# A change to a kernel

A Trainium2 kernel in raw Bass. Each change is traced through the code before it is run; then its result is given, and at the end why.

## The inputs

From the reference program:

~~~python
D_MODEL = 1024
BATCH = 1
SEQ = 256
DEPTH = 2
CTX_LEN = 256
GRID_W = 64
DIFF_HEADS = 4
DIFF_HD = 64
DIFF_VD = 2 * DIFF_HD
MLA_HEADS = 8
MLA_NOPE = 64
MLA_ROPE = 32
MLA_VD = 64
MLA_Q_RANK = 384
MLA_KV_RANK = 256
FOURIER_GROUPS = 4
FOURIER_GROUP_DIM = 128
N_BRANCHES = 3
D_FF = 2816
Q_BLOCK = 128
ROPE_BASE = 10000.0
RMS_EPS = 1e-6
N_MOD = 9
DIFF_Q_W = DIFF_HEADS * 2 * DIFF_HD
DIFF_V_W = DIFF_HEADS * DIFF_VD
FOURIER_W = FOURIER_GROUPS * FOURIER_GROUP_DIM
MLA_OUT_W = MLA_HEADS * MLA_VD
IN_SIZES = (DIFF_Q_W, DIFF_Q_W, DIFF_V_W, MLA_Q_RANK, MLA_KV_RANK, MLA_ROPE, FOURIER_W, N_BRANCHES * D_MODEL)
IN_WIDTH = sum(IN_SIZES)
kernel_name = 'hybrid_diff_mla_fourier_macaron_dit'
_drawn_inputs = setup_inputs
def setup_inputs(seed: int = 0) -> dict:
    key = jax.random.key(seed)
    ks = jax.random.split(key, 24)
    def nrm(k, shape, s):
        return jax.random.normal(k, shape, jnp.float32) * s
    def gain(k, shape):
        return 1.0 + 0.02 * jax.random.normal(k, shape, jnp.float32)
    return {
        'x': nrm(ks[0], (BATCH, SEQ, D_MODEL), 1.0),
        'c': nrm(ks[1], (BATCH, D_MODEL), 1.0),
        'ctx': nrm(ks[2], (BATCH, CTX_LEN, D_MODEL), 1.0),
        'c_ctx': nrm(ks[3], (D_MODEL,), 1.0),
        'ada_w': nrm(ks[4], (DEPTH, D_MODEL, N_MOD * D_MODEL), 0.5 * D_MODEL ** -0.5),
        'ada_b': nrm(ks[5], (DEPTH, N_MOD * D_MODEL), 0.02),
        'norm_g': gain(ks[6], (DEPTH, 3, D_MODEL)),
        'ffn_w_in': nrm(ks[7], (DEPTH, 2, D_MODEL, 2 * D_FF), D_MODEL ** -0.5),
        'ffn_w_out': nrm(ks[8], (DEPTH, 2, D_FF, D_MODEL), D_FF ** -0.5),
        'w_in': nrm(ks[9], (DEPTH, D_MODEL, IN_WIDTH), D_MODEL ** -0.5),
        'diff_lambda': nrm(ks[10], (DEPTH, 4, DIFF_HD), 0.1),
        'diff_subln_g': gain(ks[11], (DEPTH, DIFF_VD)),
        'mla_q_norm_g': gain(ks[12], (DEPTH, MLA_Q_RANK)),
        'mla_w_uq': nrm(ks[13], (DEPTH, MLA_Q_RANK, MLA_HEADS * (MLA_NOPE + MLA_ROPE)), MLA_Q_RANK ** -0.5),
        'mla_kv_norm_g': gain(ks[14], (DEPTH, MLA_KV_RANK)),
        'mla_w_ukv': nrm(ks[15], (DEPTH, MLA_KV_RANK, MLA_HEADS * (MLA_NOPE + MLA_VD)), MLA_KV_RANK ** -0.5),
        'w_branch_diff': nrm(ks[16], (DEPTH, DIFF_V_W, D_MODEL), DIFF_V_W ** -0.5),
        'w_branch_mla': nrm(ks[17], (DEPTH, MLA_OUT_W, D_MODEL), MLA_OUT_W ** -0.5),
        'w_branch_fourier': nrm(ks[18], (DEPTH, FOURIER_W, D_MODEL), FOURIER_W ** -0.5),
        'w_out': nrm(ks[19], (DEPTH, D_MODEL, D_MODEL), D_MODEL ** -0.5),
        'final_norm_g': gain(ks[20], (D_MODEL,)),
    }
def setup_inputs(seed=0):
    import zlib
    import numpy as np
    out = dict(_drawn_inputs(seed))
    spreads = {}
    factors = {'norm_g': 6.937,
     'diff_lambda': 8.0,
     'diff_subln_g': 8.0,
     'mla_q_norm_g': 8.0,
     'mla_w_uq': 2.765,
     'mla_kv_norm_g': 8.0,
     'final_norm_g': 2.957}
    for name, (base, spread) in spreads.items():
        noise = np.random.default_rng([zlib.crc32(name.encode()), seed]).standard_normal(out[name].shape)
        drawn = base * np.exp(spread * noise) if base else spread * noise
        out[name] = __import__('jax').numpy.asarray(drawn.astype(out[name].dtype))
    for name, factor in factors.items():
        out[name] = (out[name] * factor).astype(out[name].dtype)
    return out
~~~

## The kernel

This version passes the check below. Parts that the changes do not touch are left out, as marked.

~~~python
import math
from contextlib import ExitStack, nullcontext
import concourse.bass as bass
from concourse import mybir
import numpy as np
F32 = mybir.dt.float32
F32R = mybir.dt.float32r
ACT = mybir.ActivationFunctionType
ALU = mybir.AluOpType
AX_X = mybir.AxisListType.X
ds = bass.ds
P = 128
D_MODEL, SEQ, CTX_LEN, DEPTH, GRID_W = 1024, 256, 256, 2, 64
TOK = CTX_LEN + SEQ
DC = D_MODEL // P
# ... lines 16 to 19 left out
MLA_HEADS, MLA_NOPE, MLA_ROPE, MLA_VD = 8, 64, 32, 64
MLA_QD = MLA_NOPE + MLA_ROPE
Q_RANK, KV_RANK = 384, 256
QC, KVC = Q_RANK // P, KV_RANK // P
# ... lines 24 to 32 left out
MODT = N_MOD * DC
CTX, LAT = slice(0, CTX_LEN), slice(CTX_LEN, TOK)
S_X, S_C = 0, 1
# ... lines 36 to 43 stand in the diff
    c = dict(u=0, q=0, f=0, a=0, g=0, d=0, f_all=0)
    marks, units = {}, []
    def mark(name, **k):
        marks[name] = dict(c, **k)
    def add(kind, n, w, job=True):
        for _ in range(n):
            units.append((kind, w))
        c["u"] += n
        c["q"] += n if job else 0
# ... lines 53 to 62 left out
        for part, nf in enumerate(F_HALVES):
# ... lines 64 to 81 left out
    for l in range(DEPTH):
        last = l == DEPTH - 1
        ffn(l, 0, [6, 5] if not last else [6, 3])
        mark(("pre", l, 1), ada=l == 0)
        pair("proj", l == 0)
        mark(("qkv", l))
# ... lines 88 to 98 stand in the diff
        mark(("merge", l))
        add("merge", DC * NB, (1024, 512))
        c["g"] += DC * NB
# ... lines 102 to 110 left out
def build(nc, A):
    M = MARKS
    with ExitStack() as ctx:
        def sb(name, shape, dt=F32):
            return ctx.enter_context(nc.sbuf_tensor(name, shape, dt))
        def sem(name):
            return ctx.enter_context(nc.semaphore(name))
        x = sb("x_res", [P, DC, TOK])
        xnh = sb("xn_hi", [P, DC, TOK], F32R)
        xnl = sb("xn_lo", [P, DC, TOK], F32R)
# ... lines 121 to 127 stand in the diff
        cz = sb("c_split", [P, DC, 76], F32R)
        ident = sb("ident", [P, P])
        ones = sb("ones", [P, 2])
        eps = sb("eps", [P, 1])
        ada_rows = sb("ada_rows", [72, 256])
# ... lines 133 to 139 stand in the diff
        gsub = sb("gain_sub", [P, DEPTH])
        gq = sb("gain_q", [P, DEPTH * QC])
        gkv = sb("gain_kv", [P, DEPTH * KVC])
# ... lines 143 to 155 left out
        ps = ctx.enter_context(nc.psum_tensor("ps", [P, 8, 512], F32))
        B_ADA, B_T, B_ST, B_RB = 4, 5, 6, 7
        B_TR, B_O, B_S = 6, 7, 4
        SA, SB, SC, SD = (S[:, 2048 * k:2048 * (k + 1)] for k in range(4))
        def v(ap, pat, **k):
            return ap.rearrange(pat, **k)
# ... lines 162 to 170 left out
        Vt = v(SB, "p (t n) -> p t n", t=4)
        Kf = v(SC, "p (h n) -> p h n", h=4)
        Pd = v(SC, "p (b m n) -> p b m n", b=2, m=2)
# ... lines 174 to 180 stand in the diff
        YFh, YFl = (v(R[:, a:a + 2048], "p (c n) -> p c n", c=4) for a in (8192, 10240))
        Kh, Kl = YMh, YMl
# ... lines 183 to 197 stand in the diff
        out_y = v(SC, "p (m n) -> p m n", m=DC)
        raw_loaded = [sem(f"raw_loaded{k}") for k in range(RAW)]
        c_loaded = sem("c_loaded")
        x_loaded = sem("x_loaded")
        consts_loaded = sem("consts_loaded")
# ... lines 203 to 206 left out
        half_used = sem("half_used")
        psum_free = sem("psum_free")
# ... lines 209 to 229 left out
        rot_done = sem("rot_done")
        rot_used = sem("rot_used")
        part_hi = sem("part_hi")
        part_lo = sem("part_lo")
        qhi_ready = sem("qhi_ready")
        q_ready = sem("q_ready")
        qk_done = sem("qk_done")
# ... lines 237 to 243 left out
        ab_done = sem("ab_done")
        ab_ready = sem("ab_ready")
        yf_done = sem("yf_done")
# ... lines 247 to 254 stand in the diff
        phase_end = {e: sem(f"phase_end_{e}") for e in ("pe", "act", "dve", "pool")}
        block = ctx.enter_context(nc.Block())
        def streams(both):
            return [(CTX, S_C), (LAT, S_X)] if both else [(LAT, S_X)]
        def width(both):
            return slice(0, TOK) if both else LAT
        def phase_wall(eng, me, walls):
            eng.drain().then_inc(phase_end[me], 1)
# ... lines 263 to 285 left out
        def item_list(l, heads):
            items, pairs = [], []
            for h in range(heads):
                for cols, nk in [(LAT, TOK)] + ([(CTX, CTX_LEN)] if l < DEPTH - 1 else []):
                    for t in range(2):
# ... lines 291 to 296 stand in the diff
        def _(sp):
            at = {k: 0 for k in KINDS}
            W = (1024, 1024)
            def load_units(u0, body, n=1):
                per = {k: sum(b[0] == k for b in body) for k, _ in body}
                assert n == 1 or (len(body) % RAW == 0 and u0 >= RAW)
                with loop(sp, n) as i:
                    seen = dict.fromkeys(per, 0)
                    for j, (kind, w) in enumerate(body):
                        u, nth = u0 + j, at[kind] + seen[kind]
                        seen[kind] += 1
                        slot = u % RAW
                        if u >= RAW:
                            sp.wait_ge(split_ready, 2 * (u - RAW) + 2 + i * (2 * len(body)))
                        src = A[kind][nth] if n == 1 else \
                            A[kind][ds(i * per[kind] + nth, 1)].rearrange("a p n -> p (a n)")
                        if w[0] == w[1]:
                            dst = raw[:, slot, :, 0:w[0]]
                            src = src.rearrange("p (h n) -> p h n", h=2)
                        else:
                            dst = raw[:, slot].rearrange("p h n -> p (h n)")[:, 0:w[0] + w[1]]
                        sp.dma_start(dst, src).then_inc(raw_loaded[slot], 16)
                for k in per:
                    at[k] += per[k] * n
            sp.dma_start(vec[:], A["vec"]).then_inc(c_loaded, 16)
            sp.dma_start(adab[:], A["ada_b"]).then_inc(c_loaded, 16)
            load_units(0, [("ada", W)] * 2)
            sp.dma_start(x[:, :, CTX], A["ctxT"]).then_inc(x_loaded, 16)
            sp.dma_start(x[:, :, LAT], A["xT"]).then_inc(x_loaded, 16)
            load_units(2, [("ada", W)] * 2)
# ... lines 327 to 333 stand in the diff
                m = M[("pre", l, k)]
                load_units(m["u"], [("ada", W)] * (2 * m["ada"]) + [(kind, W)] * 2)
# ... lines 336 to 341 left out
            for l in range(DEPTH):
                load_ffn(l, 0)
                load_pair(l, 1, "proj")
                load_units(M[("qkv", l)]["u"], [("proj", W)] * 4)
# ... lines 346 to 353 stand in the diff
                sp.dma_start(SD[:, 0:1280], A["dft"]).then_inc(tables_loaded, 16)
                load_units(M[("merge", l)]["u"], [("merge", (1024, 512))] * 12, 2)
                load_units(M[("wout", l)]["u"], [("wout", (512, 512))] * 4, DC // 4)
                load_ffn(l, 1)
            sp.wait_ge(y_ready, Y_TOTAL)
            sp.dma_start(A["out"], out_y).then_inc(out_stored, 16)
            sp.wait_ge(out_stored, 16)
        @block.tensor
        def _(pe):
            walls, done = [0], dict(norm=0, group=0, chunk=0, item=0, pair=0, rot=0, part=0, head=0,
                                    qf=0, four=0, wout=0)
            def half(u, h, i=0, per=0):
                pe.wait_ge(split_ready, 2 * u + h + 1 + i * (2 * per))
            def pair_free(q, i=0, per=0):
                pe.wait_ge(psum_free, FREE + q - 1 + i * per)
                return 2 * (q % 2)
# ... lines 370 to 377 left out
            def feature_tile(u, h, out, k0, nk, first, last, hi, lo, cols, n=P):
                for kk in range(nk):
                    ins = product(out, wtile(u, h, kk, n), hi[:, k0 + kk, cols], lo[:, k0 + kk, cols],
                                  first and kk == 0, last and kk == nk - 1)
                return ins
# ... lines 383 to 402 left out
            def norm(groups):
# ... lines 404 to 413 left out
                for sums, cols, nch in groups:
                    pe.wait_ge(rb_used, FREE + done["group"] - 1)
                    bank = (B_RB, B_ADA)[done["group"] % 2]
# ... lines 417 to 453 left out
            def ffn(l, k):
                both = l < DEPTH - 1 or k == 0
                cols = width(both)
                for part, nf in enumerate(F_HALVES):
                    for u0, q0, f0, a0, body, n in up_runs(l, k, part):
                        per, jobs = len(body), body.count("up")
                        with loop(pe, n) as i:
                            j = 0
                            for p, kind in enumerate(body):
# ... lines 463 to 467 left out
                                for h in range(2):
                                    half(u, h, i, per)
                                    feature_tile(u, h, ps[:, b + h, cols], 0, DC, True, True, xnh, xnl, cols
                                                 ).then_inc(half_used, 1)
# ... lines 472 to 475 left out
                    pe.wait_ge(h_ready, FREE + m["f"] - 1)
                    with loop(pe, DC // 4) as i:
                        for j in range(4):
                            u = m["u"] + j
                            b = pair_free(m["q"] + j, i, 4)
                            for h in range(2):
                                half(u, h, i, 4)
                                for kk in range(nf // 2):
                                    c = h * (nf // 2) + kk
                                    if c == nf - 1:
                                        pe.wait_ge(h_ready, FREE + m["f"])
# ... lines 487 to 499 stand in the diff
                half(u, 1)
                for t in range(TOK // P):
                    rows = slice(t * P, (t + 1) * P)
# ... lines 503 to 512 left out
                ins.then_inc(half_used, 2)
            def rotate(bank, off, table, src):
                n = src.shape[0]
                done["rot"] += 1
                nc.tensor.matmul(ps[0:n, bank, off:off + SEQ], table, src, start=True, stop=True
                                 ).then_inc(rot_done, 1)
# ... lines 519 to 531 left out
            def diff_attention(l):
                items, pairs = item_list(l, DIFF_HEADS)
                a0, g0 = done["item"], done["pair"]
                for t in range(len(items) + 3):
                    if t < len(items):
                        h, g, _, col, nk = items[t]
                        if t == 0 or items[t - 1][0] != h:
                            pe.wait_ge(q_ready, done["head"] + h + 1)
                        if a0 + t >= 2:
                            pe.wait_ge(exp_done, a0 + t - 1)
# ... lines 542 to 547 left out
                        ins.then_inc(qk_done, 1)
                    if 0 <= t - 2 < len(items):
                        transposes(a0 + t - 2, items[t - 2][4], Pd[:, t % 2, 0])
                    if t >= 3 and items[t - 3][2] == 1:
                        h, g, _, _, nk = items[t - 3]
                        outputs(a0 + t - 3, g0 + g, nk, slice(0, P), slice(h * P, (h + 1) * P))
# ... lines 554 to 576 stand in the diff
                        q_hi, q_lo = (MQ[0:MLA_QD, h % 2, z, col:col + P] for z in range(2))
                        out = ps[:, B_S + t % 2, 0:nk]
                        nc.tensor.matmul(out, q_hi, MKh[0:MLA_QD, 0:nk], start=True, stop=False)
                        nc.tensor.matmul(out, q_lo, MKh[0:MLA_QD, 0:nk], start=False, stop=False)
                        nc.tensor.matmul(out, q_hi, MKl[0:MLA_QD, 0:nk], start=False, stop=True).then_inc(qk_done, 1)
                    if 0 <= t - 2 < len(items):
                        transposes(a0 + t - 2, items[t - 2][4], Pm[:, t % 2])
                    if t >= 3 and items[t - 3][2] == 1:
# ... lines 585 to 594 stand in the diff
            def fourier(l):
                m = M[("four", l)]
# ... lines 597 to 599 left out
                pe.wait_ge(psum_free, FREE + m["q"] + 2)
# ... lines 601 to 631 left out
            for l in range(DEPTH):
# ... lines 633 to 643 left out
                pe.wait_ge(psum_free, FREE + q + 2)
                pe.wait_ge(tables_loaded, 16 * (2 * l + 1))
                pe.wait_ge(mods_ready, m["a"])
                for c in range(8):
                    if c >= 2:
                        pe.wait_ge(rot_used, ROPES * l + c - 1)
# ... lines 650 to 653 left out
                pe.wait_ge(part_lo, PARTS * l + 5)
                norm([(head_squares(h), width(both), 1) for h in range(DIFF_HEADS)])
                phase_wall(pe, "pe", walls)
                m = M[("latent", l)]
# ... lines 658 to 666 stand in the diff
                pe.wait_ge(ylo_ready, FREE_NX + done["chunk"])
                m = M[("mla", l)]
# ... lines 669 to 677 left out
                with loop(pe, 2) as i:
                    for j in range(12):
# ... lines 680 to 682 left out
                        feature_tile(u, 0, ps[:, b, cols], 0, DC, True, True, xnh, xnl, cols).then_inc(half_used, 1)
                        half(u, 1, i, 12)
                        feature_tile(u, 1, ps[:, b + 1, cols], 0, 4, True, True, yh, yl, cols).then_inc(half_used, 1)
# ... lines 686 to 702 left out
        def _(act):
            walls, done = [0], dict(norm=0, y=0, item=0, pair=0, four=0, chain=0)
            def link(ins):
                done["chain"] += 1
                ins.then_inc(act_chain, 1)
                act.wait_ge(act_chain, done["chain"])
            def round_half(u, h, i=0, per=0, n=1):
                if u >= len(UNITS):
                    return
                w = ahead(u, per, n)[h]
                if h == 0:
                    act.wait_ge(raw_loaded[u % RAW], 16 * (u // RAW + 1) + i * (16 * per // RAW))
                if 2 * u + h >= 4:
                    act.wait_ge(half_used, 2 * u + h - 3 + i * (2 * per))
                nc.scalar.copy(wh[:, u % 2, h, 0:w], raw[:, u % RAW, h, 0:w]).then_inc(hi_ready, 1)
            def round_unit(u, i=0, per=0, n=1):
                for h in range(2):
                    round_half(u, h, i, per, n)
            def used(u, h, i=0, per=0):
                act.wait_ge(half_used, 2 * u + h + 1 + i * (2 * per))
# ... lines 723 to 811 left out
            def scores_exp(a, banks, dst, scale, nk):
                act.wait_ge(negmax_ready, a + 1)
                if a >= 2:
                    act.wait_ge(tr_done, a - 1)
                for m, bank in enumerate(banks):
                    ins = nc.scalar.activation(dst[m][:, 0:nk], ps[:, bank, 0:nk], ACT.Exp, bias=nm[:, a % 2, m:m + 1],
                                               scale=scale, accum_out=sm[:, a % 2, m:m + 1])
                ins.then_inc(exp_done, 1)
# ... lines 820 to 825 left out
            def diff_q(l, h):
# ... lines 827 to 830 left out
                nc.scalar.copy(QM[64:P, h % 2, 1, 0, cols], Qf[64:P, h, cols]).then_inc(qhi_ready, 1)
            def diff_attention(l):
                items, pairs = item_list(l, DIFF_HEADS)
                a0, g0 = done["item"], done["pair"]
                diff_q(l, 0)
                for t in range(len(items) + 2):
                    if t < len(items):
                        h, g, _, col, nk = items[t]
# ... lines 839 to 842 left out
                    if t >= 2:
                        h, g, tq, _, nk = items[t - 2]
                        copy_transposed(a0 + t - 2, g0 + g, tq, nk)
                done["item"] += len(items)
                done["pair"] += len(pairs)
            def mla_qk(l, h):
# ... lines 849 to 880 stand in the diff
            link(nc.scalar.activation(vsil[:], vec[:], ACT.Silu))
            act.wait_ge(dve_chain, 1)
# ... lines 883 to 885 left out
            for a in range(4):
# ... lines 887 to 891 left out
                if a:
                    for c in range(4 * a - 4, min(4 * a, DC)):
                        act.wait_ge(acc_ready, FREE + c - 1)
# ... lines 895 to 897 left out
            for l in range(DEPTH):
# ... lines 899 to 907 left out
                for c in range(4):
                    act.wait_ge(rot_used, ROPES * l + 5 + c)
                    nc.scalar.copy(Kh[:, c, :], Kf[:, c, :]).then_inc(part_hi, 1)
# ... lines 911 to 917 left out
                for j in range(3):
                    round_unit(u + 2 + j)
                norm([(cols, Q_RANK), (slice(0, TOK), KV_RANK)],
# ... lines 921 to 927 stand in the diff
                mla_attention(l)
                phase_wall(act, "act", walls)
                for c in range(4):
                    nc.scalar.copy(YMh[:, c, cols], YM[:, c, cols]).then_inc(part_hi, 1)
# ... lines 932 to 966 left out
        def _(pool):
            walls, done = [0], dict(norm=0, chunk=0, chain=0)
            def link(ins):
                done["chain"] += 1
                ins.then_inc(pool_chain, 1)
                pool.wait_ge(pool_chain, done["chain"])
# ... lines 973 to 1033 left out
        def _(dve):
            walls, done = [0], dict(norm=0, group=0, chunk=0, item=0, pair=0, part=0, head=0, qhead=0, four=0,
                                    chain=0, rot=0, qf=0, y=0)
            def link(ins):
                done["chain"] += 1
                ins.then_inc(dve_chain, 1)
                dve.wait_ge(dve_chain, done["chain"])
            def split_half(u, h, i=0, per=0, n=1):
                if u >= len(UNITS):
                    return
                w = ahead(u, per, n)[h]
                dve.wait_ge(hi_ready, 2 * u + h + 1 + i * (2 * per))
                nc.vector.tensor_tensor(wl[:, u % 2, h, 0:w], raw[:, u % RAW, h, 0:w],
                                        wh[:, u % 2, h, 0:w].bitcast(F32), ALU.subtract).then_inc(split_ready, 1)
            def split_unit(u, i=0, per=0, n=1):
                for h in range(2):
                    split_half(u, h, i, per, n)
            def used(u, h, i=0, per=0):
                dve.wait_ge(half_used, 2 * u + h + 1 + i * (2 * per))
# ... lines 1053 to 1190 left out
            def evacuate(q, copies):
                for dst, src in copies[:-1]:
                    nc.vector.tensor_copy(dst, src)
                nc.vector.tensor_copy(*copies[-1]).then_inc(psum_free, 1)
# ... lines 1195 to 1198 left out
            def rope(rows, src, rot, table, tmp, signal):
                done["rot"] += 1
                dve.wait_ge(rot_done, done["rot"])
                nc.vector.tensor_tensor(tmp, rot, table[rows, 1, :], ALU.mult)
                link(nc.vector.tensor_tensor(src, src, table[rows, 0, :], ALU.mult))
                nc.vector.tensor_tensor(src, src, tmp, ALU.add).then_inc(*signal)
            def negmax(a, banks, scale, nk):
                dve.wait_ge(qk_done, a + 1)
                n = len(banks)
                for m, bank in enumerate(banks):
                    ins = nc.vector.reduce_max(mx[:, a % 2, m:m + 1], ps[:, bank, 0:nk], AX_X)
                link(ins)
                nc.vector.tensor_scalar(nm[:, a % 2, 0:n], mx[:, a % 2, 0:n], -scale, None, ALU.mult
                                        ).then_inc(negmax_ready, 1)
# ... lines 1213 to 1230 left out
            def diff_q(l, h):
# ... lines 1232 to 1237 left out
                ins.then_inc(q_ready, 1)
            def diff_attention(l):
                items, pairs = item_list(l, DIFF_HEADS)
                a0, g0 = done["item"], done["pair"]
                diff_q(l, 0)
                for t in range(len(items) + 3):
                    if t < len(items):
                        h, g, _, col, nk = items[t]
# ... lines 1246 to 1249 left out
                        diff_weights(a0 + t - 1, l, t - 1, items[t - 1][4])
                    if t >= 3 and items[t - 3][2] == 1:
                        h, g = items[t - 3][:2]
# ... lines 1253 to 1320 stand in the diff
                for n, c in enumerate(chunks):
                    o = dst if n == 0 else tmp
                    link(nc.vector.tensor_tensor(o, c, c, ALU.mult))
# ... lines 1324 to 1326 left out
            nc.vector.memset(rs[:], 0.0).then_inc(psum_free, FREE)
            nc.vector.memset(sd[:], 0.0).then_inc(h_ready, FREE)
            nc.vector.memset(mx[:], 0.0).then_inc(rb_used, FREE)
            nc.vector.memset(nlam[:], 0.0).then_inc(merge_ready, FREE)
# ... lines 1331 to 1335 left out
            dve.wait_ge(c_loaded, 32)
            for a in range(4):
# ... lines 1338 to 1344 stand in the diff
                link(nc.vector.tensor_tensor(lamt[:, l], lam4[:, l, :, 0], lam4[:, l, :, 1], ALU.mult))
            link(nc.vector.tensor_reduce(lamp[:], lamt, axis=AX_X, op=ALU.add))
# ... lines 1347 to 1352 left out
            for l in range(DEPTH):
# ... lines 1354 to 1370 left out
                for c in range(8):
                    src = (Qf if c < 4 else Kf)[:, c % 4, LAT]
                    rope(slice(0, P), src, ps[:, 4 + c % 2, 0:SEQ], rope_d, SD[:, 256 * (c % 2):256 * (c % 2) + 256],
                         (rot_used, 1))
                    if c >= 4:
                        done["part"] += 1
                        dve.wait_ge(part_hi, done["part"])
                        nc.vector.tensor_tensor(Kl[:, c - 4, :], Kf[:, c - 4, :], Kh[:, c - 4, :].bitcast(F32),
                                                ALU.subtract).then_inc(part_lo, 1)
# ... lines 1380 to 1386 left out
                ins.then_inc(part_lo, 1)
# ... lines 1388 to 1392 left out
                for j in range(3):
                    split_unit(u + 2 + j)
# ... lines 1395 to 1406 stand in the diff
                norm([(cols, [(CQ[:, c, :], [(cols, gq[:, l * QC + c:l * QC + c + 1], None)])
                              for c in range(QC)]),
# ... lines 1409 to 1418 stand in the diff
                    values(m["u"] + j, m["q"] + j, 256 * j)
                mla_attention(l)
                phase_wall(dve, "dve", walls)
                for c in range(4):
                    done["part"] += 1
                    dve.wait_ge(part_hi, done["part"])
                    nc.vector.tensor_tensor(YMl[:, c, cols], YM[:, c, cols], YMh[:, c, cols].bitcast(F32),
                                            ALU.subtract).then_inc(part_lo, 1)
# ... lines 1427 to 1440 left out
                with loop(dve, 2) as i:
                    for j in range(12):
# ... lines 1443 to 1450 left out
                        if b == 0:
                            nc.vector.tensor_tensor(dst, s_, y_, ALU.mult).then_inc(psum_free, 1)
                        else:
                            dve.wait_ge(merge_ready, FREE + n_add)
                            nc.vector.tensor_tensor(prod[:, b - 1, cols], s_, y_, ALU.mult).then_inc(psum_free, 1)
                            dve.wait_ge(psum_free, FREE + q + 1 + i * 12)
                            dve.wait_ge(merge_ready, FREE + n_add + b - 1)
                            nc.vector.tensor_tensor(dst, dst, prod[:, b - 1, cols], ALU.add).then_inc(merge_ready, 1)
# ... lines 1459 to 1465 left out
    return nc
def _rows(w):
# ... lines 1468 to 1473 stand in the diff
        freqs = np.power(np.float32(ROPE_BASE), -np.arange(nf, dtype=np.float32) / nf)
        t = np.arange(SEQ)
        ar = (t // GRID_W).astype(np.float32)[:, None] * freqs
        ac = (t % GRID_W).astype(np.float32)[:, None] * freqs
        ang = np.concatenate([ar, ar, ac, ac], -1).T
        return np.stack([np.cos(ang), np.sin(ang)], 1).astype(np.float32)
    def rotation(n, dim, first):
        r, q = np.zeros((n, n), np.float32), dim // 4
        for base in range(first, n, dim):
            for m in range(dim):
                if (m // q) % 2 == 0:
                    r[base + m + q, base + m] = -1.0
                else:
                    r[base + m - q, base + m] = 1.0
# ... lines 1488 to 1494 stand in the diff
    s = (SEQ * P) ** -0.5
# ... lines 1496 to 1502 stand in the diff
        out[kind].append(np.concatenate([h.reshape(P, -1) for h in halves], 1))
    for l in range(DEPTH):
# ... lines 1505 to 1521 left out
            tiles(c)
        for c in (0, 256):
# ... lines 1524 to 1530 stand in the diff
        wkv = _rows(I["mla_w_ukv"][l]).reshape(P, KVC, MLA_HEADS, P)
# ... lines 1532 to 1538 stand in the diff
        for m in range(0, D_MODEL, P):
            for b in range(NB):
# ... lines 1541 to 1544 left out
def kernel(**inputs):
# ... lines 1546 to 1548 left out
    I = {k: _np.asarray(v_) for k, v_ in inputs.items()}
# ... lines 1550 to 1562 left out
    A = {k[3:]: nc.dram_tensor(k, v_.shape, F32, kind="ExternalInput").ap() for k, v_ in arrays.items()}
    A["out"] = nc.dram_tensor("out", (P, DC, SEQ), F32, kind="ExternalOutput").ap()
# ... lines 1565 to 1568 left out
~~~

## The check

Each version is built for the chip and then run in the instruction-level simulator with its race detector on. The run must end, and the outputs must be finite and agree with the reference within bounds. A version can fail by a data race, a semaphore race, a deadlock, NaN or inf, wrong values, a read of memory that it has not written, or a refusal by the build. The simulator fills memory that was never written with NaN and refuses most reads of bytes that still belong to an earlier tile.

## Change 1, to the kernel above

~~~diff
--- before.py
+++ after.py
@@ -36,8 +36,8 @@
 FREE = 2
 FREE_NX = 4
 WALLS = 8
-ROPES = 9
-PARTS = 11
+ROPES = 8
+PARTS = 12
 DVE_LAM = 1 + DEPTH + 1
 Y_TOTAL = DEPTH * (3 * DC + DIFF_HEADS + QC + KVC) + DC
 def unit_plan():
@@ -88,11 +88,11 @@
         add("proj", 4, (1024, 1024))
         mark(("latent", l))
         add("proj", 2, (1024, 1024))
-        add("kr", 1, (1024, 768))
+        add("kr", 1, (1024, 1024))
         mark(("mla", l))
         add("kvv", 2, (256, 256))
         for _ in range(4):
-            add("uq", 1, (QC * MLA_QD, QC * MLA_QD))
+            add("uq", 1, (QC * P, QC * P))
             add("kvk", 1, (256, 256))
         mark(("four", l))
         add("proj", 2, (1024, 1024))
@@ -121,7 +121,7 @@
         raw = sb("w_raw", [P, RAW, 2, H])
         wh = sb("w_hi", [P, 2, 2, H], F32R)
         wl = sb("w_lo", [P, 2, 2, H], F32R)
-        R = sb("split_scratch", [P, 12288], F32R)
+        R = sb("split_scratch", [P, 13312], F32R)
         S = sb("scratch", [P, 8192])
         mods = sb("mods", [P, 2, DEPTH * MODT])
         adab = sb("ada_bias", [P, DEPTH * MODT])
@@ -133,7 +133,6 @@
         ada_sum = sb("ada_sum", [P, 8])
         rope_d = sb("rope_d", [P, 2, SEQ])
         rope_m = sb("rope_m", [P, 2, SEQ])
-        kr = sb("k_rope", [MLA_QD, TOK])
         rope_t = sb("rope_tmp", [P, SEQ])
         gains = sb("gains", [P, DEPTH * 3 * DC])
         gfin = sb("gain_final", [P, DC])
@@ -174,7 +173,6 @@
         WT = v(SD, "p (b k n) -> p b k n", b=2, k=4)
         CQ = v(S[:, 4096 + 1024:4096 + 1024 + 2560], "p (c n) -> p c n", c=5)
         Pm = v(SC[:, 0:1024], "p (b n) -> p b n", b=2)
-        QF = v(SC[:, 1024:2048], "p (b n) -> p b n", b=2)
         YM = v(SA, "p (c n) -> p c n", c=4)
         YDh, YDl = (v(R[:, a:a + 2048], "p (c n) -> p c n", c=4) for a in (0, 2048))
         YMh, YMl = (v(R[:, a:a + 2048], "p (c n) -> p c n", c=4) for a in (4096, 6144))
@@ -183,15 +181,16 @@
         QM = v(R[:, 8192:12288], "p (b m z n) -> p b m z n", b=2, m=2, z=2)
         CNh, CNl = (v(R[:, a:a + 1536], "p (c n) -> p c n", c=3) for a in (4096, 5632))
         CKh, CKl = (v(R[:, a:a + 1024], "p (c n) -> p c n", c=2) for a in (7168, 8192))
-        MKh, MKl = R[:, 9216:9728], R[:, 9728:10240]
+        MK = [(R[:, 9216:9728], R[:, 9728:10240]),
+              (R[:, 12288:12800], R[:, 12800:13312])]
         MQ = v(R[:, 10240:12288], "p (b z n) -> p b z n", b=2, z=2)
+        kr = SB[0:MLA_QD, 1536:2048]
         Ff = v(SC, "p (g n) -> p g n", g=4)
         AB = v(SB[:, 0:1024], "p (b t n) -> p b t n", b=2, t=2)
         DFT_D = SD[:, 0:256]
         DFT_C = v(SD[:, 256:768], "p (t n) -> p t n", t=2)
         DFT_S = v(SD[:, 768:1280], "p (t n) -> p t n", t=2)
         ROT_D = SD[:, 1280:1408]
-        ROT_M = sb("rope_rot_m", [MLA_QD, MLA_QD])
         MG = v(S[:, 4096:8192], "p (m n) -> p m n", m=DC)
         sig = v(SA[:, 0:1024], "p (b n) -> p b n", b=2)
         prod = v(SA[:, 1024:2048], "p (b n) -> p b n", b=2)
@@ -247,8 +246,7 @@
         yf_hi = sem("yf_hi")
         yf_ready = sem("yf_ready")
         nt_ready = sem("nt_ready")
-        qf_ready = sem("qf_ready")
-        mpair_ready = sem("mpair_ready")
+        mq_ready = sem("mq_ready")
         dve_chain = sem("dve_chain")
         act_chain = sem("act_chain")
         pool_chain = sem("pool_chain")
@@ -291,6 +289,12 @@
                         items.append((h, len(pairs), t, cols.start + t * P, nk))
                     pairs.append((h, cols, nk))
             return items, pairs
+        def mla_extras(l, t):
+            per = 2 * len(item_list(l, 1)[0])
+            i, s = divmod(t, per)
+            head = 2 * i + 1 if s == per // 8 else 2 * i + 2 if s == 6 * per // 8 else None
+            halves = [(i + 1, p) for p in range(4) if s == per * (2 + p) // 8 and i + 1 < MLA_HEADS // 2]
+            return (head if head is not None and head < MLA_HEADS else None), halves
         def head_squares(h):
             return SC[:, 512 * h:512 * (h + 1)]
         @block.sync
@@ -327,7 +331,7 @@
             for dst, src in ((gains[:], A["norm_g"]),
                              (gfin[:], A["final_g"]), (gsub[:], A["sub_g"]), (gq[:], A["q_g"]),
                              (gkv[:], A["kv_g"]), (rope_d[:], A["rope_d"]), (rope_m[:], A["rope_m"]),
-                             (ROT_M[:], A["rot_m"]), (SD[:, 0:512], A["lam"])):
+                             (SD[:, 0:512], A["lam"])):
                 sp.dma_start(dst, src).then_inc(consts_loaded, 16)
             load_units(4, [("ada", W)] * 4)
             def load_pair(l, k, kind):
@@ -346,8 +350,8 @@
                 for e in phase_end:
                     sp.wait_ge(phase_end[e], WALLS * l + 1)
                 sp.dma_start(ROT_D, A["rot_d"]).then_inc(tables_loaded, 16)
-                load_units(M[("latent", l)]["u"], [("proj", W)] * 2 + [("kr", (1024, 768))]
-                           + [("kvv", (256, 256))] * 2 + [("uq", (QC * MLA_QD,) * 2), ("kvk", (256, 256))] * 4)
+                load_units(M[("latent", l)]["u"], [("proj", W)] * 2 + [("kr", W)]
+                           + [("kvv", (256, 256))] * 2 + [("uq", (QC * P,) * 2), ("kvk", (256, 256))] * 4)
                 load_units(M[("four", l)]["u"], [("proj", W)] * 2)
                 for e in phase_end:
                     sp.wait_ge(phase_end[e], WALLS * l + 6)
@@ -487,13 +491,11 @@
                                     ins = product(ps[:, b, cols], wtile(u, h, kk), hh[:, c, cols], hl[:, c, cols],
                                                   c == 0, c == nf - 1)
                                 ins.then_inc(half_used, 1)
-            def proj(u, q, cols0, cols1=None, n1=P, k=DC, n=P, hi=(xnh, xnh), lo=(xnl, xnl)):
+            def proj(u, q, cols0, cols1=None):
                 b = pair_free(q)
                 for h, cols in ((0, cols0), (1, cols1 or cols0)):
-                    w = n if h == 0 or n != P else n1
                     half(u, h)
-                    feature_tile(u, h, ps[0:w, b + h, cols], 0, k, True, True, hi[h], lo[h], cols, w
-                                 ).then_inc(half_used, 1)
+                    feature_tile(u, h, ps[:, b + h, cols], 0, DC, True, True, xnh, xnl, cols).then_inc(half_used, 1)
             def proj_tokens(u, q, k, hi, lo):
                 b = pair_free(q)
                 half(u, 0)
@@ -554,23 +556,25 @@
                 done["item"] += len(items)
                 done["pair"] += len(pairs)
                 done["head"] += DIFF_HEADS
-            def mla_units(l, i):
+            def mla_half(l, i, p):
                 m = M[("mla", l)]
-                cols = width(l < DEPTH - 1)
                 u, q = m["u"] + 2 + 2 * i, m["q"] + 2 + 2 * i
-                proj(u, q, cols, k=QC, n=MLA_QD, hi=(CNh, CNh), lo=(CNl, CNl))
-                proj(u + 1, q + 1, slice(0, TOK), k=KVC, hi=(CKh, CKh), lo=(CKl, CKl))
-                done["qf"] += 1
-                pe.wait_ge(qf_ready, done["qf"])
-                for j in range(2):
-                    rotate(2 * (q % 2) + j, 0, ROT_M[:], QF[0:MLA_QD, j, LAT])
+                h = p % 2
+                if p < 2:
+                    b, cols, k, hi, lo = pair_free(q), width(l < DEPTH - 1), QC, CNh, CNl
+                else:
+                    b, cols, k, hi, lo = pair_free(q + 1), slice(0, TOK), KVC, CKh, CKl
+                half(u + p // 2, h)
+                feature_tile(u + p // 2, h, ps[:, b + h, cols], 0, k, True, True, hi, lo, cols).then_inc(half_used, 1)
             def mla_attention(l):
                 items, pairs = item_list(l, MLA_HEADS)
                 a0, g0 = done["item"], done["pair"]
-                mla_units(l, 0)
+                for p in range(4):
+                    mla_half(l, 0, p)
                 for t in range(len(items) + 3):
                     if t < len(items):
                         h, g, _, col, nk = items[t]
+                        MKh, MKl = MK[h % 2]
                         if t == 0 or items[t - 1][0] != h:
                             pe.wait_ge(q_ready, done["head"] + h + 1)
                         pe.wait_ge(exp_done, a0 + t - 1)
@@ -585,10 +589,9 @@
                         h, g, _, _, nk = items[t - 3]
                         outputs(a0 + t - 3, g0 + g, nk, slice(64 * (h % 2), 64 * (h % 2) + 64),
                                 slice(h * MLA_VD, (h + 1) * MLA_VD))
-                    if 0 < t < len(items):
-                        h = items[t][0]
-                        if h % 2 and items[t - 1][0] != h and h < MLA_HEADS - 1:
-                            mla_units(l, h // 2 + 1)
+                    if t < len(items):
+                        for i, p in mla_extras(l, t)[1]:
+                            mla_half(l, i, p)
                 done["item"] += len(items)
                 done["pair"] += len(pairs)
                 done["head"] += MLA_HEADS
@@ -658,9 +661,7 @@
                 u, q = m["u"], m["q"]
                 proj(u, q, width(both))
                 proj(u + 1, q + 1, width(both), slice(0, TOK))
-                proj(u + 2, q + 2, slice(0, TOK), n1=MLA_QD)
-                pe.wait_ge(psum_free, FREE + q + 3)
-                rotate(B_T, 0, ROT_M[:], kr[:, LAT])
+                proj(u + 2, q + 2, slice(0, TOK))
                 pe.wait_ge(part_lo, PARTS * l + 6)
                 norm([(SB[:, 0:512], width(both), QC), (SB[:, 512:1024], slice(0, TOK), KVC)])
                 phase_wall(pe, "pe", walls)
@@ -849,32 +850,32 @@
                 m = M[("mla", l)]
                 cols = width(l < DEPTH - 1)
                 i, j = h // 2, h % 2
-                uk, qk = m["u"] + 3 + 2 * i, m["q"] + 3 + 2 * i
-                act.wait_ge(mpair_ready, 4 * l + i + 1)
-                act.wait_ge(qk_done, done["item"] + h * len(item_list(l, 1)[0]))
-                nc.scalar.copy(MQ[0:MLA_QD, j, 0, cols], QF[0:MLA_QD, j, cols])
-                used(uk, 1)
-                nc.scalar.copy(MKh[0:64, :], ps[0:64, 2 * (qk % 2) + j, :]).then_inc(qhi_ready, 1)
+                u, q = m["u"] + 2 + 2 * i, m["q"] + 2 + 2 * i
+                if h >= 2:
+                    act.wait_ge(qk_done, done["item"] + (h - 1) * len(item_list(l, 1)[0]))
+                act.wait_ge(mq_ready, MLA_HEADS * l + h + 1)
+                nc.scalar.copy(MQ[0:MLA_QD, j, 0, cols], ps[0:MLA_QD, 2 * (q % 2) + j, cols])
+                used(u + 1, j)
+                nc.scalar.copy(MK[j][0][0:64, :], ps[0:64, 2 * ((q + 1) % 2) + j, :]).then_inc(qhi_ready, 1)
+            def mla_round(l, i, p):
+                round_half(M[("mla", l)]["u"] + 2 + 2 * i + p // 2 + 2, p % 2)
             def mla_attention(l):
                 items, pairs = item_list(l, MLA_HEADS)
                 a0, g0 = done["item"], done["pair"]
-                m = M[("mla", l)]
-                for j in range(2):
-                    round_unit(m["u"] + 2 + 2 + j)
+                for p in range(4):
+                    mla_round(l, 0, p)
+                mla_qk(l, 0)
                 for t in range(len(items) + 2):
+                    head, halves = mla_extras(l, t) if t < len(items) else (None, [])
                     if t < len(items):
-                        h, g, _, col, nk = items[t]
-                        if t == 0 or items[t - 1][0] != h:
-                            mla_qk(l, h)
-                        scores_exp(a0 + t, (B_S + t % 2,), [Pm[:, t % 2]], MLA_QD ** -0.5, nk)
+                        scores_exp(a0 + t, (B_S + t % 2,), [Pm[:, t % 2]], MLA_QD ** -0.5, items[t][4])
+                    if head is not None:
+                        mla_qk(l, head)
                     if t >= 2:
                         h, g, tq, _, nk = items[t - 2]
                         copy_transposed(a0 + t - 2, g0 + g, tq, nk)
-                    if 0 < t < len(items):
-                        h = items[t][0]
-                        if h % 2 and items[t - 1][0] != h and h < MLA_HEADS - 1:
-                            for j in range(2):
-                                round_unit(m["u"] + 2 + 2 * (h // 2 + 1) + 2 + j)
+                    for i, p in halves:
+                        mla_round(l, i, p)
                 done["item"] += len(items)
                 done["pair"] += len(pairs)
             act.wait_ge(c_loaded, 32)
@@ -921,7 +922,8 @@
                      [(c % 4, CNh[:, c, :], cols) for c in range(QC)]
                      + [((QC + c) % 4, CKh[:, c, :], slice(0, TOK)) for c in range(KVC)], nx)
                 phase_wall(act, "act", walls)
-                nc.scalar.copy(MKh[64:MLA_QD, :], kr[64:MLA_QD, :]).then_inc(part_hi, 1)
+                for h in range(2):
+                    nc.scalar.copy(MK[h][0][64:MLA_QD, :], kr[64:MLA_QD, :]).then_inc(part_hi, 1)
                 u = M[("mla", l)]["u"]
                 for j in range(2):
                     round_unit(u + 2 + j)
@@ -1253,68 +1255,53 @@
                         take_output(g0 + g, Qf[:, h, pairs[g][1]], slice(0, P))
                 done["item"] += len(items)
                 done["pair"] += len(pairs)
-            def mla_units(l, i):
+            def rope_rows(out, rope_psum, rotated_psum):
+                link(nc.vector.tensor_tensor(rope_t[64:MLA_QD, :], rotated_psum, rope_m[MLA_QD:P, 1, :], ALU.mult))
+                link(nc.vector.tensor_tensor(out, rope_psum, rope_m[64:MLA_QD, 0, :], ALU.mult))
+                return nc.vector.tensor_tensor(out, out, rope_t[64:MLA_QD, :], ALU.add)
+            def mla_rope(l, h):
                 m = M[("mla", l)]
-                cols = width(l < DEPTH - 1)
-                u, q = m["u"] + 2 + 2 * i, m["q"] + 2 + 2 * i
-                for j in range(2):
-                    split_unit(u + 2 + j)
-                used(u, 1)
-                for j in range(2):
-                    ins = nc.vector.tensor_copy(QF[0:MLA_QD, j, cols], ps[0:MLA_QD, 2 * (q % 2) + j, cols])
-                ins.then_inc(qf_ready, 1)
-                done["qf"] += 1
-                dve.wait_ge(qf_ready, done["qf"])
-                rows = slice(64, MLA_QD)
-                for j in range(2):
-                    done["rot"] += 1
-                    dve.wait_ge(rot_done, done["rot"])
-                    rot = ps[rows, 2 * (q % 2) + j, 0:SEQ]
-                    src = QF[rows, j, LAT]
-                    ins = nc.vector.tensor_tensor(rope_t[rows, :], rot, rope_m[rows, 1, :], ALU.mult)
-                    if j:
-                        ins.then_inc(psum_free, 1)
-                        dve.wait_ge(psum_free, FREE + q + 1)
-                    else:
-                        link(ins)
-                    link(nc.vector.tensor_tensor(src, src, rope_m[rows, 0, :], ALU.mult))
-                    ins = nc.vector.tensor_tensor(src, src, rope_t[rows, :], ALU.add)
-                    if j:
-                        ins.then_inc(mpair_ready, 1)
-                    else:
-                        link(ins)
+                u, q = m["u"] + 2 + 2 * (h // 2), m["q"] + 2 + 2 * (h // 2)
+                bank = ps[:, 2 * (q % 2) + h % 2, LAT]
+                used(u, h % 2)
+                rope_rows(bank[64:MLA_QD], bank[64:MLA_QD], bank[MLA_QD:P]).then_inc(mq_ready, 1)
             def mla_qk(l, h):
                 m = M[("mla", l)]
                 cols = width(l < DEPTH - 1)
-                i, j = h // 2, h % 2
-                qk = m["q"] + 3 + 2 * i
+                j, q = h % 2, m["q"] + 2 + 2 * (h // 2)
                 done["qhead"] += 1
                 dve.wait_ge(qhi_ready, done["qhead"])
-                ins = nc.vector.tensor_tensor(MKl[0:64, :], ps[0:64, 2 * (qk % 2) + j, :],
-                                              MKh[0:64, :].bitcast(F32), ALU.subtract)
+                nc.vector.tensor_tensor(MQ[0:MLA_QD, j, 1, cols], ps[0:MLA_QD, 2 * (q % 2) + j, cols],
+                                        MQ[0:MLA_QD, j, 0, cols].bitcast(F32), ALU.subtract)
+                nc.vector.tensor_tensor(MK[j][1][0:64, :], ps[0:64, 2 * ((q + 1) % 2) + j, :],
+                                        MK[j][0][0:64, :].bitcast(F32), ALU.subtract).then_inc(q_ready, 1)
                 if j:
-                    ins.then_inc(psum_free, 1)
-                nc.vector.tensor_tensor(MQ[0:MLA_QD, j, 1, cols], QF[0:MLA_QD, j, cols],
-                                        MQ[0:MLA_QD, j, 0, cols].bitcast(F32), ALU.subtract).then_inc(q_ready, 1)
+                    dve.drain().then_inc(psum_free, 2)
+            def mla_split(l, i, p):
+                split_half(M[("mla", l)]["u"] + 2 + 2 * i + p // 2 + 2, p % 2)
             def mla_attention(l):
                 items, pairs = item_list(l, MLA_HEADS)
                 a0, g0 = done["item"], done["pair"]
-                mla_units(l, 0)
+                for p in range(4):
+                    mla_split(l, 0, p)
+                mla_rope(l, 0)
+                mla_qk(l, 0)
                 for t in range(len(items) + 3):
+                    head, halves = mla_extras(l, t) if t < len(items) else (None, [])
+                    if head is not None:
+                        mla_rope(l, head)
                     if t < len(items):
-                        h, g, _, col, nk = items[t]
-                        new = t == 0 or items[t - 1][0] != h
-                        if new:
-                            mla_qk(l, h)
-                        negmax(a0 + t, (B_S + t % 2,), MLA_QD ** -0.5, nk)
+                        negmax(a0 + t, (B_S + t % 2,), MLA_QD ** -0.5, items[t][4])
                     if 1 <= t <= len(items):
                         mla_weights(a0 + t - 1, t - 1, items[t - 1][4])
-                    if t < len(items) and new and h % 2 and h < MLA_HEADS - 1:
-                        mla_units(l, h // 2 + 1)
                     if t >= 3 and items[t - 3][2] == 1:
                         h, g = items[t - 3][:2]
                         rows = slice(64 * (h % 2), 64 * (h % 2) + 64)
                         take_output(g0 + g, YM[rows, h // 2, pairs[g][1]], rows)
+                    if head is not None:
+                        mla_qk(l, head)
+                    for i, p in halves:
+                        mla_split(l, i, p)
                 done["item"] += len(items)
                 done["pair"] += len(pairs)
             def sum_of_squares(dst, chunks, tmp):
@@ -1338,7 +1325,7 @@
                 split_unit(2 * a + 2)
                 split_unit(2 * a + 3)
                 ada_vectors(a)
-            dve.wait_ge(consts_loaded, 16 * 9)
+            dve.wait_ge(consts_loaded, 16 * 8)
             lam4 = SD[:, 0:512].rearrange("p (l a b d) -> p l a b d", l=DEPTH, a=2, b=2)
             lamt = SD[:, 512:768].rearrange("p (l a d) -> p l a d", l=DEPTH, a=2)
             for l in range(DEPTH):
@@ -1395,12 +1382,12 @@
                     used(u + j, 1)
                     b = 2 * ((q + j) % 2)
                     c0_, c1_ = (cols if j < 2 else slice(0, TOK)), (cols if j < 1 else slice(0, TOK))
-                    evacuate(q + j, [(CQ[:, 2 * j, c0_], ps[:, b, c0_]),
-                                     (CQ[:, 2 * j + 1, c1_], ps[:, b + 1, c1_]) if j < 2 else
-                                     (kr[:], ps[0:MLA_QD, b + 1, :])])
-                dve.wait_ge(psum_free, FREE + q + 3)
-                rows = slice(64, MLA_QD)
-                rope(rows, kr[rows, LAT], ps[rows, B_T, 0:SEQ], rope_m, rope_t[rows, :], (rot_used, 1))
+                    if j < 2:
+                        evacuate(q + j, [(CQ[:, 2 * j, c0_], ps[:, b, c0_]), (CQ[:, 2 * j + 1, c1_], ps[:, b + 1, c1_])])
+                        continue
+                    nc.vector.tensor_copy(CQ[:, 4, :], ps[:, b, :])
+                    rope_rows(kr[64:MLA_QD, LAT], ps[64:MLA_QD, b + 1, LAT], ps[MLA_QD:P, b + 1, LAT])
+                    evacuate(q + j, [(kr[64:MLA_QD, CTX], ps[64:MLA_QD, b + 1, CTX])])
                 sum_of_squares(SB[:, cols], [CQ[:, c, cols] for c in range(QC)], SB[:, 1024:1024 + cols.stop - cols.start])
                 sum_of_squares(SB[:, 512:1024], [CQ[:, QC + c, :] for c in range(KVC)], SB[:, 1024:1536])
                 dve.drain().then_inc(part_lo, 1)
@@ -1409,10 +1396,12 @@
                       (slice(0, TOK), [(CQ[:, QC + c, :], [(slice(0, TOK), gkv[:, l * KVC + c:l * KVC + c + 1], None)])
                                        for c in range(KVC)])], nx)
                 phase_wall(dve, "dve", walls)
-                done["part"] += 1
-                dve.wait_ge(part_hi, done["part"])
-                nc.vector.tensor_tensor(MKl[64:MLA_QD, :], kr[64:MLA_QD, :], MKh[64:MLA_QD, :].bitcast(F32),
-                                        ALU.subtract).then_inc(part_lo, 1)
+                for h in range(2):
+                    done["part"] += 1
+                    dve.wait_ge(part_hi, done["part"])
+                    nc.vector.tensor_tensor(MK[h][1][64:MLA_QD, :], kr[64:MLA_QD, :],
+                                            MK[h][0][64:MLA_QD, :].bitcast(F32), ALU.subtract).then_inc(part_lo, 1)
+                dve.wait_ge(part_lo, PARTS * l + 8)
                 m = M[("mla", l)]
                 for j in range(2):
                     split_unit(m["u"] + 2 + j)
@@ -1468,6 +1457,8 @@
     return w.reshape(-1, P, w.shape[-1]).transpose(1, 0, 2)
 def _cols(v_):
     return np.ascontiguousarray(v_.reshape(-1, P).T)
+ROTATED = np.arange(MLA_ROPE).reshape(2, 2, -1)[:, ::-1].reshape(-1)
+HEAD_COLS = np.concatenate([np.arange(MLA_QD), MLA_NOPE + ROTATED])
 def _tables():
     def rope(dim):
         nf = dim // 4
@@ -1488,7 +1479,9 @@
         return r
     rope_d = np.concatenate([rope(DIFF_HD)] * 2)
     rope_m = np.zeros((P, 2, SEQ), np.float32)
-    rope_m[MLA_NOPE:MLA_QD] = rope(MLA_ROPE)
+    rope_m[MLA_NOPE:MLA_QD, 0] = rope(MLA_ROPE)[:, 0]
+    sign = np.where(np.arange(MLA_ROPE) // (MLA_ROPE // 4) % 2 == 0, -1, 1).astype(np.float32)
+    rope_m[MLA_QD:, 1] = rope(MLA_ROPE)[:, 1] * sign[:, None]
     k, n = np.arange(P), np.arange(SEQ)
     ang_d = 2 * np.pi * (np.outer(k, k) % P) / P
     ang_n = 2 * np.pi * (np.outer(n, n) % SEQ) / SEQ
@@ -1496,7 +1489,7 @@
     cn, sn = (f(ang_n).reshape(2, P, SEQ).transpose(1, 0, 2).reshape(P, 2 * SEQ) for f in (np.cos, np.sin))
     dft = np.concatenate([np.cos(ang_d) * s, np.sin(ang_d) * s, cn, -sn], 1).astype(np.float32)
     return dict(rope_d=rope_d, rope_m=rope_m, rot_d=rotation(P, DIFF_HD, 0),
-                rot_m=rotation(MLA_QD, MLA_ROPE, MLA_NOPE), dft=dft)
+                dft=dft)
 def _pack(I):
     out = {k: [] for k in KINDS}
     def put(kind, *halves):
@@ -1524,7 +1517,8 @@
             put("proj", w[:, :, o[2] + c:o[2] + c + 256])
         for c in (0, 256):
             tiles(o[3] + c)
-        put("kr", w[:, :, o[5] - P:o[5]], w[:, :, o[5] - MLA_NOPE:o[6]])
+        put("kr", w[:, :, o[5] - P:o[5]],
+            np.concatenate([w[:, :, o[5] - MLA_NOPE:o[6]], w[:, :, o[5] + ROTATED]], -1))
         for c in (0, 256):
             tiles(o[6] + c)
         wq = _rows(I["mla_w_uq"][l])
@@ -1532,7 +1526,7 @@
         for h in (0, 4):
             put("kvv", wkv[:, :, h:h + 4, MLA_NOPE:])
         for h in range(0, MLA_HEADS, 2):
-            put("uq", *(wq[:, :, (h + j) * MLA_QD:(h + j + 1) * MLA_QD] for j in range(2)))
+            put("uq", *(wq[:, :, (h + j) * MLA_QD + HEAD_COLS] for j in range(2)))
             put("kvk", *(wkv[:, :, h + j] for j in range(2)))
         wb = [_rows(I[n][l]) for n in ("w_branch_diff", "w_branch_mla", "w_branch_fourier")]
         wo = _rows(I["w_out"][l])
~~~

### Trace

1. Hunks in order.
- Constants: ROPES 9→8, PARTS 11→12.
- Units: kr widths (1024,1024), uq 3·128 per half.
- R grows to 13312. `kr` and `ROT_M` tensors go, `QF` goes.
- `MK` becomes two pairs, at R[9216:10240] and R[12288:13312]. `kr` becomes SB[0:96,1536:2048].
- `mq_ready` replaces `qf_ready` and `mpair_ready`. `mla_extras` is new.
- SP: one constant DMA fewer, new widths.
- PE: simpler `proj`, `mla_half`, no rotations outside diff.
- ACT: `mla_qk` reads q from PSUM, `mla_round` by halves, two kr copies.
- DVE: `rope_rows`, `mla_rope`, new `mla_qk`, `mla_split`, consts wait 128, new kr evacuation, two MKl rope splits, a part_lo wait.
- Host: ROTATED, HEAD_COLS, rope_m, packing.

2. Host values. `ROTATED` is [8..15,0..7,24..31,16..23]. The old matrix gave -src[m+8] for even groups and +src[m-8] for odd ones. The columns match, and `sign` is -1 on even groups, applied to the sine rows 96..127. Cosine stays in rows 64..95. The kr half has 96+32 = 128 columns, so 8·128 = 1024. The uq half has 3·128 = 384 on pack, unit plan and load alike. The values agree.

3. Constants. The list held nine DMAs and now holds eight; DVE waits 16·8. Waits by other engines, if any, are left out.

4. PARTS. Per layer part_lo gets 4 (K) +1 (head squares) +1 (latent squares) +2 (MK) +4 (YM) = 12. The new wait PARTS*l+8 falls just after the two MK increments. part_hi goes through `done["part"]`: 4+2+4, and ACT gives the same 4, 2 and 4. ROPES: 8 diff rotations remain, kr's rot_used increment has gone. PE's and DVE's rot_done counts both lose the MLA rotations.

5. kr in SB. Vt covers all of SB, with t=3 exactly at 1536:2048. Could `values` overwrite kr before it is read? ACT's copies precede part_hi, DVE waits for both, both subtracts precede `dve.wait_ge(part_lo, PARTS * l + 8)`, and `values` comes later on DVE. Closed. In the latent phase the squares use 0:512, 512:1024 and 1024:1536, none of which touches kr. Earlier Vt reads by PE sit before a phase wall. Whether the left-out norm code uses SB above 1536 is not shown.

6. Removed wait `psum_free, FREE + q + 3` on DVE: it also ordered the CQ writes before `sum_of_squares`. A same-engine read after write on VectorE needs a wait or an explicit drain; the automatic DRAIN does not make it safe, as the Trainium skill's VectorE page says. Now the CQ[:,4] copy is followed by `rope_rows`, whose `link` waits on an instruction issued after all five CQ copies. VectorE is a strict FIFO queue, and an increment on the later instruction stands for earlier ones just as `evacuate` and `negmax` use it. The squares read no kr. The final add and the CTX copy are covered by later drains and the wall. Ordered.

7. `rope_rows` operands. First multiply: PSUM rows 96..127 and rope_m rows 96..127, output rope_t at 64. The two inputs share quadrant 3; the output quadrant differs. The in-place multiply takes one PSUM input and one SBUF input, writing fp32 to PSUM. The add takes PSUM plus rope_t at 64; for kr both SBUF inputs start at 64. At most one PSUM tensor input each time, and all writes are 4-byte. `rope_t` is linked before the add. Between heads, the next write to it follows a qhi_ready wait, which follows mq_ready; after kr's rope the drain and the wall come before it. Legal and ordered.

8. Extras by hand. Layer 0: 4 items per head, per = 8; head 2i+1 at s=1, halves p=0..3 at s=2,3,4,5, head 2i+2 at s=6. Layer 1: per = 4; head 2i+1 at s=0, p=0,1 at s=1, p=2,3 at s=2, head 2i+2 at s=3. At i=3 no halves and head 8 is dropped. Every head 1..7 appears once, before its first item t = 4h or 2h.

9. PSUM banks. q of i and i+1 differ by 2, so the same four banks are reused. `mla_half(i+1,0)` waits FREE+q+1, where q is pair i's job number. Before the drain the count is FREE+q; the drain after head 2i+1 adds 2, giving FREE+q+2. p=2 wants FREE+q+2, also met. For i=0 it waits FREE+m.q+1 and FREE+m.q+2, given by the two `values`. Has ACT finished reading by then? DVE's `mla_qk` waited qhi_ready, set on ACT's second copy. Closed. Scores use banks 4 and 5, transposes 6, outputs 7.

10. A bank conflict between engines: while DVE ropes bank q+0 for head 0, PE may write q+1 or the k pair, which are other banks. `used(u, h % 2)` guards the first. ACT's q read follows mq_ready. DVE's MQ low read follows qhi_ready. No common bank is open to two engines.

11. MQ and MK reuse. Head h writes slot h%2 last read by head h-2. `act.wait_ge(qk_done, done["item"] + (h - 1) * per-head)` requires heads 0..h-2 complete: h=2 in layer 1 wants 2 items, h=7 wants 12. DVE's low writes follow via qhi_ready. MK rope rows 64:96 hold constant kr values across heads, and copies touch only 0:64. PE's read of the rope rows is covered: DVE has waited on part_lo 8 before any q_ready. The second slot's R columns have no other tenant.

12. Deadlock. Before the loop ACT rounds units m.u+4 and +5, waiting on halves of m.u+2 and +3, which PE runs once they are split; ACT and DVE prepared them earlier. DVE splits, ropes head 0, ACT copies, DVE subtracts, q_ready. Layer 1, t=0: DVE ropes head 1, negmax(0), then waits on ACT, which does exp(0) and copies. PE at t=1 waits for that drain, which needs nothing from PE after scores 0. Layer 0, t=2: PE's half p=0 is on unit m.u+4, split before the loop; ACT rounds m.u+6 half 0 after it, DVE splits it. At t=6 DVE ropes head 2, whose half was used at t=2. Outputs at t need ACT's transposed copy from t-1. Last group (i=3, entered at halves of i=2): rounding reaches m.u+10 and +11, the next phase's proj units, as before. No cycle.

13. Counts across layers: mq_ready 8l+h+1 fits eight increments per layer; psum_free gets 2 per MLA pair for its 2 jobs; q_ready one per head.

14. Space. Growth is 4096 B for R, less 2048 for kr and 384 for ROT_M: net 1664 B per partition. With RAW left out the total cannot be formed. At RAW=4 the printed tensors give: x, xnh, xnl 49152; raw, wh, wl 65536; R 53248; S 32768; other printed ones about 11200. That is near 212000 of roughly 212992, with small tensors unseen. This stays the open risk.

15. Weighing. Counts, banks, order and host tables all close. The riskiest new access is kr under Vt, closed by `dve.wait_ge(part_lo, PARTS * l + 8)`; next is bank reuse, closed by the drain's increment of 2. What remains is the unseen space total and left-out waits with fixed counts. The forecast is a pass.

Verdict before the run: it passes the check (chance of passing: 82 in 100).

### Result

The version passed the check.

## Why change 1 passed

A near version failed with a data race:

~~~text
RaceCondition: Single-core race (core 0)
WRITE(scratch) without proper synchronization with prior op READ(scratch) which is DVE instruction #574, but this WRITE is only synchronized with DVE instructions through #572.
Prior Instruction I-15841 : DVE TensorTensor wait:S[part_hi]>=6 out=[dt.float32r@split_scratch_set+864768:[[13312, 32], [1, 512]]] in=[dt.float32@scratch_set+527872:[[8192, 32], [1, 512]], dt.float32@split_scratch_set+864256:[[13312, 32], [1, 512]]] op=AluOpType.subtract  update:S[part_lo]++1
[cut]
~~~

From that version to this one:

~~~diff
--- before.py
+++ after.py
@@ -1402,4 +1402,5 @@
                     nc.vector.tensor_tensor(MK[h][1][64:MLA_QD, :], kr[64:MLA_QD, :],
                                             MK[h][0][64:MLA_QD, :].bitcast(F32), ALU.subtract).then_inc(part_lo, 1)
+                dve.wait_ge(part_lo, PARTS * l + 8)
                 m = M[("mla", l)]
                 for j in range(2):
~~~

The risky move is `kr = SB[0:MLA_QD, 1536:2048]`. `Vt` spreads all of SB over four tiles of 512 columns, so kr lies exactly under its last tile, and DVE calls `values(...)` soon after the two `MK[h][1][64:MLA_QD, :]` subtracts. Before the change kr was its own tensor, `sb("k_rope", [MLA_QD, TOK])`, so no such overwrite existed.

The near version lacks only `dve.wait_ge(part_lo, PARTS * l + 8)`. Its message names DVE #574, waiting `part_hi>=6` (4 K copies plus 2 MK copies). It reads scratch at 527872 = 64·8192 + 3584, which is kr at column 2048 + 1536, and writes split scratch column 12800, the low half of slot 1. A later write to scratch was ordered only through #572. The writer is cut from the message; likely it is a copy into `Vt` by `values`.

In this version part_lo reaches 4 + 1 + 1 + 2 = 8 only when both subtracts have completed, and `values` comes after the wait. The message says only that the write is synchronized with DVE through #572; if the writer is DVE's own copy in `values`, as is likely, issue order on DVE does not satisfy the checker. ACT's reads of kr are covered by the `part_hi` waits. How the missing wait would behave on the chip: not run.

The trace in hindsight. The forecast was right. Step 5 decided it: it put kr at "t=3 exactly at 1536:2048" and closed the overwrite with the same line whose absence made the near version fail; step 4 supplied the count of 8. The pass settles step 14's open space total: the build accepts it. It also settles, for the simulator, the left-out waits that steps 3 and 15 left open. Step 5's remarks on norm scratch and on earlier `Vt` reads before a wall, and step 9's count from the two `values`, rested on left-out lines; the run found no fault there.

When a separate tensor becomes a view inside a reused scratch buffer, find the next writer of those bytes, even on the reader's own engine, and require before that write a wait on the last reader's increment or on that of a later compute instruction or drain of its engine, direct or through a chain of waits and increments on other engines, with the count summed, or an explicit drain where reader and writer share the engine, or a phase wall.
